# A change to a kernel

A Trainium2 kernel in Tile. Each change is traced through the code before it is run; then its result is given, and at the end why.

## The inputs

From the reference program:

~~~python
D_MODEL = 2048
BATCH = 1
SEQ = 256
DEPTH = 1
CHUNK = 64
Q_BLOCK = 128
SB_HEADS = 8
SB_HEAD_DIM = 128
D_SB = SB_HEADS * SB_HEAD_DIM
D_CONV = D_MODEL // 2
CONV_WIDTH = 31
D_FF = 4 * D_MODEL
EPS = 1e-6
IN_SPLITS = (D_SB, D_SB, D_SB, D_CONV, D_CONV, D_MODEL, D_MODEL)
D_IN = sum(IN_SPLITS)
MEM_LEN = 256
RMS_EPS = 1e-6
DN_HEAD_DIM = 128
DN_WIDTH = D_MODEL // 2
DN_HEADS = DN_WIDTH // DN_HEAD_DIM
DN_CONV = 4
DN_CHUNK = 64
RW_HEAD_DIM = 64
RW_WIDTH = D_MODEL - DN_WIDTH
RW_HEADS = RW_WIDTH // RW_HEAD_DIM
RW_DECAY_LORA = 64
RW_AAA_LORA = 64
RW_GATE_LORA = 128
RW_GN_EPS = 64e-5
DN_COLS = 4 * DN_WIDTH + 2 * DN_HEADS
RW_COLS = 3 * RW_WIDTH + RW_DECAY_LORA + RW_AAA_LORA + RW_GATE_LORA
IN_COLS = DN_COLS + RW_COLS
XA_HEADS = 4
XA_HEAD_DIM = 128
XA_WIDTH = XA_HEADS * XA_HEAD_DIM
FFN_HIDDEN = 4 * D_MODEL
_drawn_inputs = setup_inputs
def setup_inputs(seed=0):
    out = dict(first_inputs(seed))
    for name, value in second_inputs(seed + 1).items():
        if name != "x":
            out[name + "_2"] = value
    return out
def setup_inputs(seed=0):
    import zlib
    import numpy as np
    out = dict(_drawn_inputs(seed))
    spreads = {}
    factors = {'g_conv_ln': 3.865,
     'b_conv_ln': 4.654,
     'g_post_mix': 3.362,
     'g_pre_mlp': 3.772,
     'g_post_mlp': 4.06,
     'mix_norm_w_2': 4.854,
     'dn_norm_w_2': 64.0,
     'rw_w2_2': 64.0,
     'rw_a0_2': 5.393,
     'rw_a2_2': 5.964,
     'rw_k_k_2': 64.0,
     'rw_k_a_2': 8.0,
     'rw_ln_w_2': 175.908,
     'rw_ln_b_2': 200.0,
     'xa_norm_w_2': 42.911,
     'mem_norm_w_2': 43.053,
     'ffn_norm_w_2': 35.328,
     'final_norm_w_2': 21.082}
    for name, (base, spread) in spreads.items():
        noise = np.random.default_rng([zlib.crc32(name.encode()), seed]).standard_normal(out[name].shape)
        drawn = base * np.exp(spread * noise) if base else spread * noise
        out[name] = jnp.asarray(drawn.astype(out[name].dtype))
    for name, factor in factors.items():
        out[name] = (out[name] * factor).astype(out[name].dtype)
    return out
~~~

## The kernel

This version passes the check below. Parts that the changes do not touch are left out, as marked.

~~~python
from contextlib import ExitStack
import numpy as np
import concourse.bass as bass
import concourse.tile as tile
from concourse import mybir
F32 = mybir.dt.float32
F32R = mybir.dt.float32r
AF = mybir.ActivationFunctionType
ALU = mybir.AluOpType
AX = mybir.AxisListType
PSUM = bass.MemoryType.PSUM
T = 256
KT = 16
# ... lines 14 to 37 left out
def _const_arrays():
# ... lines 39 to 48 left out
    c2 = np.zeros((128, _C2W[0]), np.float32)
    c2[:, _C2["blk"]] = (j // 64) == (t // 64)
    u = np.arange(64)[None, :]
    c2[:, _C2["rwmask"]] = np.concatenate([j % 64 < u, j % 64 <= u], 1)
    r = np.ones((128, 256), np.float32)
    r[:, ::64] = 0
    c2[:, _C2["reset"]] = r
    c2[:, _C2["lev"]] = np.concatenate([((j // (2 * b)) == (t // (2 * b))) & ((j // b) != (t // b)) for b in (16, 32, 64)], 1)
# ... lines 57 to 59 left out
    c2[:, _C2["d16"]] = (j % 16) == np.arange(16)[None, :]
    return c0, c1, c2
MMC = 0.1088
PE_ENG = mybir.EngineType.PE
KAPPA = float(np.exp(-0.5))
class Flow:
    def __init__(self, tc, off):
# ... lines 67 to 73 stand in the diff
        blocked = None
        while self.chains or fill:
            live = [c for c in self.chains if c[1] is None or c[1] in self.ev]
            c = next((c for c in live if c[0] <= self.clock), None)
            if c is None and fill and (blocked is None or blocked in self.ev):
                try:
                    blocked = next(fill)
                except StopIteration:
                    fill = None
                continue
            c = c or min(live, key=lambda c: c[0])
            self.clock = max(self.clock, c[0])
            try:
                with self.tc.high_priority(self.off) if self.off else ExitStack():
                    r = next(c[2])
                c[1] = r if isinstance(r, tuple) else None
                if c[1] is None:
                    c[0] = self.clock + r
            except StopIteration:
                self.chains.remove(c)
class Counted:
    def __init__(self, eng, flow):
        self.eng, self.flow = eng, flow
    def matmul(self, ps, a, b, **k):
        n = b.free_size() if hasattr(b, "free_size") else int(np.prod(b.shape[1:]))
        self.flow.clock += n * 4 / 2400.0
        return self.eng.matmul(ps, a, b, **k)
    def transpose(self, *a):
        self.flow.clock += 0.109
        return self.eng.transpose(*a)
class Builder:
    def __init__(self, tc, d):
        self.tc, self.nc, self.d = tc, tc.nc, d
        self.te = self.nc.tensor
        self.L, self.LE, self.UN, self.OFF, self.LB = 1.6, 13.0, 2, 0, 7.0
        self.ERW, self.EDN = self.nc.gpsimd, self.nc.vector
# ... lines 110 to 130 stand in the diff
        j %= 4
        s = slice(j * 128, j * 128 + 128)
        nc = self.nc
        nc.tensor.matmul(ps, hi[:, s], act[:, 0], start=first, stop=False)
        nc.tensor.matmul(ps, hi[:, s], act[:, 1], start=False, stop=False)
        nc.tensor.matmul(ps, lo[:, s], act[:, 0], start=False, stop=last)
    def pmm(self):
        self.mmn += 1
# ... lines 139 to 171 stand in the diff
    def tmp(self, tag="t", bufs=None):
        tag, bufs = self.alias.get(tag, (tag, bufs or 1))
        return self.tp.tile([128, T], F32, tag=tag, name=tag, bufs=bufs)
    def new_acc(self, tag="acc"):
        return [self.tmp(f"{tag}{i}") for i in range(2)]
    def sq_acc(self, acc, src, i):
        nc = self.nc
        a = acc[i % 2]
        if i < 2:
            nc.scalar.activation(a, src, AF.Square)
        else:
            s = self.tmp("sq", 2)
            nc.scalar.activation(s, src, AF.Square)
            (nc.gpsimd if i % 2 else nc.vector).tensor_tensor(a, a, s, ALU.add)
    def rstd(self, acc, n, eps, tag):
        nc = self.nc
        c = self.tp.tile([128, 3, 2], F32, tag="rc", name="rc", bufs=2)
        m, y, z = c[:, 0], c[:, 1], c[:, 2]
        for i in range(2):
            ps = self.psm(2)
            for j in range(2):
                nc.tensor.matmul(ps[:, 0:1], acc[j][:, i * 128:i * 128 + 128], self.ones[:, 0:1], start=j == 0, stop=j == 1)
            nc.vector.tensor_scalar(m[:, i:i + 1], ps[:, 0:1], 1.0 / n, eps, ALU.mult, ALU.add)
        nc.scalar.activation(y, m, AF.Ln)
        nc.scalar.activation(y, y, AF.Exp, scale=-0.5)
        nc.vector.tensor_tensor(z, y, y, ALU.mult)
        nc.vector.scalar_tensor_tensor(z, z, -0.5, m, ALU.mult, ALU.mult)
        nc.vector.scalar_tensor_tensor(y, z, 1.5, y, ALU.add, ALU.mult)
        pb = self.psm(T)
        for i in range(2):
            nc.tensor.matmul(pb[:, i * 128:i * 128 + 128], y[:, i:i + 1].to_broadcast([128, 128]), self.ident, start=True, stop=True)
        r = self.rp.tile([128, T], F32, tag=tag, name=tag)
        nc.vector.tensor_copy(r, pb)
        return r
    def sigm(self, out, x):
        nc = self.nc
        nc.scalar.activation(out, x, AF.Abs)
        nc.scalar.activation(out, out, AF.Exp, scale=-1.0)
        nc.scalar.activation(out, out, AF.Ln, bias=1.0)
        nc.vector.scalar_tensor_tensor(out, x, 0.0, out, ALU.min, ALU.subtract)
        nc.scalar.activation(out, out, AF.Exp)
# ... lines 213 to 215 left out
    def vmul(self, a, b, tag="t"):
        t = self.tmp(tag)
        self.nc.vector.tensor_tensor(t, a, b, ALU.mult)
        return t
    def run(self):
        tc, nc, d = self.tc, self.nc, self.d
        self.b_raw, self.b_hi = 4, 6
        self.alias = {}
        self.pst = "sd"
        self.mmt, self.mmn = ("mm", "sa"), 0
        with ExitStack() as es:
            pool = lambda **k: es.enter_context(tc.tile_pool(**k))
# ... lines 228 to 237 stand in the diff
            self.ident, self.ones = cst[:, 0:128], cst[:, 128:256]
            nc.scalar.dma_start(self.pv, d["pv"])
            nc.scalar.dma_start(cst, d["c0"])
            with ExitStack() as s1:
                self.mix1(s1)
            with ExitStack() as s2:
                self.ffn1(s2)
            with ExitStack() as s3:
                self.mix2(s3)
            with ExitStack() as s4:
                self.xattn(s4)
            with ExitStack() as s5:
                self.ffn2(s5)
    def mem_prep(self):
        nc = self.nc
        first = not hasattr(self, "rm")
        acc = self.new_acc("mac") if first else None
        self.ma = []
        for i in range(KT):
            m = self.tmp("mem", 2)
            nc.sync.dma_start(m, self.d["mem"][i])
# ... lines 259 to 278 stand in the diff
        self.tp = pool(name="tmp", bufs=ntmp)
        return pool
    def sumsq(self, tiles):
        acc = self.new_acc()
        for i, t in enumerate(tiles):
            self.sq_acc(acc, t, i)
# ... lines 285 to 305 stand in the diff
            t = self.vmul(pa, rs, "t2")
            u = cvu.tile([128, 30 + T], F32, tag="cvu", name="u")
            nc.gpsimd.memset(u[:, 0:30], 0.0)
            nc.vector.scalar_tensor_tensor(u[:, 30:30 + T], t, B(24 + i), sb, ALU.add, ALU.mult)
            us.append(u)
        self.ln_exp_tables(sig)
        self.pst = "sm"
        osb = []
        for h in range(8):
            pq, pk, pvv = (self.proj(win(j * 8 + h), xa) for j in range(3))
            q = self.vmul(pq, rs, "q")
            nc.vector.tensor_scalar(q, q, B(h), 128.0 ** -0.5, ALU.add, ALU.mult)
            k = self.vmul(pk, rs, "k")
            nc.scalar.activation(k, k, AF.Identity, bias=B(8 + h))
            v = self.vmul(pvv, rs, "v")
            nc.scalar.activation(v, v, AF.Identity, bias=B(16 + h))
            pt = self.psm(T)
            for i in range(2):
                nc.tensor.transpose(pt[:, i * 128:i * 128 + 128], v[:, i * 128:i * 128 + 128], self.ident)
# ... lines 325 to 343 left out
            po = self.psm(T)
# ... lines 345 to 380 left out
        mean = self.tmp("mean", 1)
        nc.scalar.activation(mean, pm, AF.Copy, scale=1.0 / 1024)
# ... lines 383 to 386 left out
        for i, c in enumerate(cv):
            nc.vector.tensor_tensor(c, c, rc, ALU.mult)
            s = self.tmp("t", 2)
            nc.scalar.activation(s, c, AF.Sigmoid, bias=self.col("b_conv_ln", i), scale=self.col("g_conv_ln", i))
            nc.vector.tensor_scalar(c, c, self.col("g_conv_ln", i), self.col("b_conv_ln", i), ALU.mult, ALU.add)
            nc.gpsimd.tensor_tensor(c, c, s, ALU.mult)
            ocv.append(self.split(c))
        mg = []
        for i in range(KT):
            if i + 2 < KT:
                gate(i + 2)
            w = self.load(d["w_sc"][i])
            p1, p2 = self.pmm(), self.pmm()
            for k in range(8):
                self.mm3(p1, w, k, osb[k], k == 0, k == 7)
            for k in range(8):
                self.mm3(p2, w, 8 + k, ocv[k], k == 0, k == 7)
            g = gates.pop(i)
            for t, p in zip(g, (p1, p2)):
                nc.vector.tensor_tensor(t, t, p, ALU.mult)
            nc.gpsimd.tensor_tensor(g[0], g[0], g[1], ALU.add)
# ... lines 408 to 437 stand in the diff
            nc.scalar.activation(u, u, AF.Square)
# ... lines 439 to 449 stand in the diff
                    ps = self.pmm()
# ... lines 451 to 461 stand in the diff
        acc = self.new_acc("fac")
        def accumulate(g, i, ps):
            if g == 0:
                nc.scalar.copy(f[i], ps)
            else:
# ... lines 467 to 489 stand in the diff
        d16 = c2[:, _C2["d16"]]
        lev = c2[:, _C2["lev"]].rearrange("p (l s) -> p l s", l=3)[:, 0:nl]
        flat = lambda t, m: t[:].rearrange("p a b -> p (a b)") if m == 3 else t[:].rearrange("p a b c -> p (a b c)")
        tl = lambda shape, tag, **k: self.tp.tile([128] + shape, F32, tag=tg + tag, name=tg + tag, **k)
# ... lines 494 to 496 left out
        nc.vector.tensor_reduce(uc, dg[:].rearrange("p n (g k) -> p n k g", k=16), AX.X, ALU.add)
# ... lines 498 to 500 left out
        for q in range(2):
            ud = tl([h, 16, 16], "z", bufs=2)
            (nc.gpsimd if q else nc.vector).tensor_tensor(ud, uc[:, q * h:q * h + h].unsqueeze(2).to_broadcast([128, h, 16, 16]),
                                    d16.unsqueeze(1).unsqueeze(3).to_broadcast([128, h, 16, 16]), ALU.mult)
            uds.append(ud)
        yield 2.5
# ... lines 507 to 557 left out
    def rnorm(self, ps, scale, eps, tag):
        nc = self.nc
        r = self.tmp(tag)
        nc.scalar.activation(r, ps, AF.Ln, bias=eps, scale=scale)
        nc.scalar.activation(r, r, AF.Exp, scale=-0.5)
        return r
    def shift(self, ps, mu, out, rs):
        nc = self.nc
        p = self.tp.tile([128, T + 1], F32, tag="sp", name="sp")
        nc.gpsimd.memset(p[:, 0:1], 0.0)
        nc.vector.tensor_tensor(p[:, 1:], ps, rs, ALU.mult)
        dd = self.tmp("sd")
        nc.gpsimd.tensor_tensor(dd, p[:, 0:T], p[:, 1:], ALU.subtract)
# ... lines 571 to 574 left out
            fn(bd[s, :, h, :], s)
    @staticmethod
    def c4(ap):
# ... lines 578 to 592 stand in the diff
        self.bd = bd = {}
        for nm in ("b", "k", "v", "a0", "a1", "m0", "m1"):
            t = cp.tile([128, 4, 2, 2, 64] if nm[0] == "m" else [128, 4, 2, 64], F32, name=f"bd{nm}")
            nc.gpsimd.memset(t, 0.0)
            bd[nm] = t
        win = d["w_in2"]
# ... lines 599 to 605 stand in the diff
            self.sg = sg = cp.tile([128, T], F32, name="sg")
# ... lines 607 to 624 stand in the diff
        ps = self.pmm()
        n = len(acts)
        for k in range(n):
            self.mm3(ps, w, k, acts[k], k == 0, k == n - 1)
            self.flow.clock += 3 * MMC
# ... lines 630 to 643 stand in the diff
            fl.add(self.rwkv(i, *rw), 1.5)
            yield ("dna", i - 1)
            cs = []
            for j in range(3):
                ps = yield from self.punits(win[6 + 6 * i + j], xa)
                cs.append(self.dconv(i, j, ps, rs))
            fl.add(self.deltanet(i, *cs), 4.0)
        for h in range(8):
            yield ("dn", h)
            ps = yield from self.punits(win[51 + h], xa)
            z = self.tmp("dc0")
            nc.vector.tensor_tensor(z, ps, rs, ALU.mult)
            s = self.tmp("dsa")
            self.sigm(s, z)
            nc.gpsimd.tensor_tensor(z, z, s, ALU.mult)
            o = self.odn[h]
            nc.vector.tensor_tensor(o, o, z, ALU.mult)
    def rwkv(self, i, k, r, v):
        nc, te, c2, lw, sg, bd, fl = self.nc, self.te, self.c2, self.lw, self.sg, self.bd, self.flow
# ... lines 663 to 671 left out
        pa = self.psm(T, "sa")
# ... lines 673 to 675 left out
        nc.scalar.activation(zx, pw, AF.Identity, bias=self.col("rw_w0", i))
# ... lines 677 to 685 left out
        nc.scalar.activation(zx, pa, AF.Identity, bias=self.col("rw_a0", i))
        self.sigm(a, zx)
        kk = self.tmp("kk")
        nc.scalar.activation(kk, k, AF.Square, scale=self.col("rw_k_k", i))
        yield 2.0
        pn = self.psm(T, "sa")
        te.matmul(pn, blk, kk, start=True, stop=True)
# ... lines 693 to 695 left out
        nc.scalar.activation(sig, sig, AF.Exp, scale=-KAPPA)
        em = self.tmp("em")
        nc.scalar.activation(em, dd, AF.Exp, scale=KAPPA)
        nc.scalar.activation(dd, dd, AF.Exp, scale=-KAPPA)
# ... lines 700 to 703 left out
        nc.scalar.activation(rn, rn, AF.Exp, scale=-0.5)
# ... lines 705 to 710 left out
        nc.scalar.activation(a, a, AF.Identity, bias=self.omk[:, 0, i:i + 1], scale=self.col("rw_k_a", i))
# ... lines 712 to 718 left out
        nc.scalar.activation(k, k, AF.Copy, scale=self.col("rw_r_k", i))
# ... lines 720 to 739 left out
        pb = self.psm(T, "sa")
        te.matmul(pb, blk, k, start=True, stop=True)
# ... lines 742 to 756 left out
        for c in range(4):
# ... lines 758 to 766 left out
            sa = self.tp.tile([128, 128], F32, tag="sa", name="sa", bufs=2)
# ... lines 768 to 789 left out
        te.matmul(pm, blk, y, start=True, stop=True)
# ... lines 791 to 795 left out
        te.matmul(pvv, blk, sq, start=True, stop=True)
        rn = self.rnorm(pvv, 1.0 / 64, self.col("epsgn"), "yr")
        nc.vector.tensor_tensor(y, y, rn, ALU.mult)
        nc.scalar.activation(y, y, AF.Identity, bias=self.col("rw_ln_b", i), scale=self.col("rw_ln_w", i))
        nc.gpsimd.tensor_tensor(y, y, bon, ALU.add)
        pg = self.psm(T, "sa")
        te.matmul(pg, g2, sg, start=True, stop=True)
        nc.vector.tensor_tensor(y, y, pg, ALU.mult)
        self.orw[i] = y
    def dn_gates(self, ps, rs, cp):
        nc = self.nc
        G = cp.tile([64, T], F32, name="G")
        g = self.tmp("dz")[0:64]
        nc.gpsimd.memset(G, 0.0)
        nc.vector.tensor_tensor(g, ps[0:64], rs[0:64], ALU.mult)
        self.sigm(G[32:40], g[32:40])
        x = g[0:8]
        nc.vector.tensor_scalar(x, x, self.pv[0:8, _PV["dn_dt"]:_PV["dn_dt"] + 1], None, ALU.add)
        e = self.tmp("dsq")[0:8]
        nc.scalar.activation(e, x, AF.Abs)
        nc.scalar.activation(e, e, AF.Exp, scale=-1.0)
        nc.scalar.activation(e, e, AF.Ln, bias=1.0)
        nc.vector.scalar_tensor_tensor(e, x, 0.0, e, ALU.max, ALU.add)
        ea = cp.tile([8, 1], F32, name="ea")
        nc.scalar.activation(ea, self.pv[0:8, _PV["dn_a_log"]:_PV["dn_a_log"] + 1], AF.Exp)
        nc.vector.tensor_scalar(e, e, ea[:, 0:1], -1.0, ALU.mult, ALU.mult)
# ... lines 822 to 830 stand in the diff
        nc.vector.tensor_copy(gc[:, 1], pv[:, :, 32:40])
        nc.vector.tensor_scalar(gc[:, 2], pv[:, :, 32:40], -1.0, None, ALU.mult)
# ... lines 833 to 838 stand in the diff
        nc.gpsimd.memset(p[:, 0:3], 0.0)
        nc.vector.tensor_tensor(p[:, 3:], ps, rs, ALU.mult)
        c = self.tmp(f"dc{j}")
        w = lambda m: self.col("dn_conv", m * 24 + j * 8 + h)
        nc.scalar.activation(c, p[:, 0:T], AF.Copy, scale=w(0))
        for m in range(1, 4):
            nc.vector.scalar_tensor_tensor(c, p[:, m:m + T], w(m), c, ALU.mult, ALU.add)
        s = self.tmp("dsa")
# ... lines 847 to 849 left out
    def deltanet(self, h, q, k, v):
        nc, te, c2, fl = self.nc, self.te, self.c2, self.flow
        yield ("dn", h - 1)
        kq = self.tp.tile([128, 2, 2, 128], F32, tag="kq", name="kq")
        v2 = lambda t: t.rearrange("p (c s) -> p c s", c=2)
        for n_, (src, sc) in enumerate(((k, 1.0), (q, 128.0 ** -0.5))):
            sq = self.tmp("dsq")
# ... lines 857 to 867 left out
        for n_, src in enumerate((v[:, 0:128], v[:, 128:256], kq[:, 0, 0])):
# ... lines 869 to 882 left out
        at = self.tp.tile([128, 2, 128], F32, tag="dat", name="dat")
# ... lines 884 to 893 left out
        for c in range(2):
# ... lines 895 to 907 left out
            if c == 0:
# ... lines 909 to 915 left out
                po = self.psm(128, "sd")
                te.matmul(po, vn, at[:, 0], start=True, stop=True)
            else:
                qg = t128("dqg")
                nc.scalar.activation(qg, gb[:, 128:256], AF.Exp)
                nc.gpsimd.tensor_tensor(qg, qg, kq[:, 1, 1], ALU.mult)
                po = self.psm(128, "sd")
                te.matmul(po, S, qg, start=True, stop=False)
                te.matmul(po, vn, at[:, 1], start=False, stop=True)
            nc.scalar.copy(o[:, c * 128:c * 128 + 128], po)
            yield self.L
        sq = self.tmp("dsq")
        nc.scalar.activation(sq, o, AF.Square)
        pn = self.psm(T, "sd")
        te.matmul(pn, self.ones, sq, start=True, stop=True)
        rn = self.rnorm(pn, 1.0 / 128, self.col("eps6"), "drn")
        nc.vector.scalar_tensor_tensor(o, o, self.col("dn_norm"), rn, ALU.mult, ALU.mult)
        self.odn[h] = o
# ... lines 934 to 981 stand in the diff
    a = w.reshape(g, kt, 128, N // (128 * outs), outs, 128)
    return np.ascontiguousarray(a.transpose(0, 3, 2, 4, 1, 5)).reshape(-1, 128, outs * kt * 128)
def _cols(v):
    return v.reshape(-1, 128).T
def _host(inp):
    f = {k: np.asarray(v)[0] if k != "final_norm_w_2" else np.asarray(v) for k, v in inp.items()}
    xt = lambda a: np.ascontiguousarray(a.T).reshape(KT, 128, T)
    out = {"x": xt(f["x"]), "mem": xt(f["mem_2"])}
    out["w_in"] = _tiles(f["w_in"], 16, 1)
    out["w_sc"] = _tiles(np.concatenate([f["w_sb_out"], f["w_conv_out"]], 0), 16, 1)
    out["w_o"] = _tiles(f["w_o"], 16, 1)
    out["w_up"] = _tiles(f["w_up"], 16, 1)
    out["w_down"] = _tiles(f["w_down"], 8, 2)
    w = f["w_in_2"]
    z = lambda n: np.zeros((2048, n), np.float32)
    R = 4112
    parts = [w[:, R + 3072:R + 3200], w[:, R + 3200:R + 3328], w[:, 4096:4104], z(24), w[:, 4104:4112], z(88)]
    for i in range(8):
        for base in (1024, 0, 2048):
            parts.append(w[:, R + base + i * 128:R + base + i * 128 + 128])
        for base in (0, 1024, 2048):
            parts.append(w[:, base + i * 128:base + i * 128 + 128])
# ... lines 1004 to 1010 stand in the diff
    out["w1"] = _tiles(f["ffn_w1_2"], 16, 1)
    out["w2"] = _tiles(f["ffn_w2_2"], 8, 2)
    out["wa"] = np.concatenate([f["rw_w2_2"], f["rw_a2_2"]], 0)
    out["g2"] = np.ascontiguousarray(f["rw_g2_2"].reshape(128, 8, 128).transpose(1, 0, 2))
    pv = np.zeros((128, _PVN[0]), np.float32)
    def put(name, a):
        a = a.reshape(-1)
        n = -(-a.size // 128)
        b = np.zeros(n * 128, np.float32)
        b[:a.size] = a
        pv[:, _PV[name]:_PV[name] + n] = _cols(b)
    for name, key in [("g_pre_mix",) * 2, ("b_in",) * 2, ("w_dw",) * 2, ("b_dw",) * 2, ("g_conv_ln",) * 2, ("b_conv_ln",) * 2,
                      ("g_post_mix",) * 2, ("g_pre_mlp",) * 2, ("g_post_mlp",) * 2, ("mix_norm", "mix_norm_w_2"),
                      ("dn_conv", "dn_conv_w_2"), ("rw_w0", "rw_w0_2"), ("rw_a0", "rw_a0_2"), ("rw_k_k", "rw_k_k_2"),
                      ("rw_k_a", "rw_k_a_2"), ("rw_r_k", "rw_r_k_2"), ("rw_ln_w", "rw_ln_w_2"), ("rw_ln_b", "rw_ln_b_2"),
                      ("rw_mu", "rw_mu_2"), ("xa_norm", "xa_norm_w_2"), ("mem_norm", "mem_norm_w_2"), ("ffn_norm", "ffn_norm_w_2"),
                      ("final_norm", "final_norm_w_2"), ("dn_norm", "dn_norm_w_2"), ("dn_a_log", "dn_a_log_2"), ("dn_dt", "dn_dt_bias_2")]:
# ... lines 1028 to 1033 left out
def kernel_body(tc, d):
    Builder(tc, d).run()
def kernel(**inputs):
    import concourse.bacc as _bacc
    from concourse.bass_utils import run_bass_kernel_spmd as _run
    arrays = {f"in_{k}": v for k, v in _host(inputs).items()}
    nc = _bacc.Bacc("TRN2", target_bir_lowering=False, num_devices=1)
    d = {k[3:]: nc.dram_tensor(k, v.shape, F32, kind="ExternalInput").ap() for k, v in arrays.items()}
    d["out"] = nc.dram_tensor("out_0", (KT, 128, T), F32, kind="ExternalOutput").ap()
    with tile.TileContext(nc) as tc:
        kernel_body(tc, d)
    r = _run(nc, [arrays], core_ids=[0])
    o = r.results[0]["out_0"]
    return np.ascontiguousarray(o.reshape(2048, T).T)[None]
~~~

## The check

Each version is built for the chip and then run in the instruction-level simulator with its race detector on. The run must end, and the outputs must be finite and agree with the reference within bounds. A version can fail by a data race, a semaphore race, a deadlock, NaN or inf, wrong values, a read of memory that it has not written, or a refusal by the build. The simulator fills memory that was never written with NaN and refuses most reads of bytes that still belong to an earlier tile. Tile gives a tile its slot at its first write; tiles of one tag take their slots in the order in which the code first writes them, while other ready work may be reordered; a deadlock over slots is found when the kernel is built.

## Change 1, to the kernel above

~~~diff
--- before.py
+++ after.py
@@ -67,7 +67,7 @@
         self.tc, self.off = tc, off
         self.clock = 0.0
         self.chains = []
-        self.ev = {(n, -1) for n in ("rwa", "rwb", "rws", "dna", "dn")}
+        self.ev = {(n, -1) for n in ("rwa", "rwb", "rws", "dna")}
     def add(self, gen, lat):
         self.chains.append([self.clock + lat, None, gen])
     def run(self, fill):
@@ -110,21 +110,23 @@
     def col(self, name, i=0):
         c = _PV[name] + i
         return self.pv[:, c:c + 1]
-    def load(self, src, xs=((), ())):
-        nc = self.nc
+    def raw(self, src, i):
+        r = self.wp.tile([128, 1024], F32, tag="raw", name="raw", bufs=self.b_raw)
+        self.nc.sync.dma_start(r, src[:, i * 1024:i * 1024 + 1024])
+        return r
+    def wsplit(self, raw, j):
+        nc = self.nc
+        hi = self.wp.tile([128, 512], F32R, tag="hi", name="hi", bufs=self.b_hi)
+        lo = self.wp.tile([128, 512], F32R, tag="lo", name="lo", bufs=self.b_hi)
+        r = raw[:, j * 512:j * 512 + 512]
+        nc.scalar.copy(hi, r)
+        nc.vector.tensor_tensor(lo, r, hi[:].bitcast(F32), ALU.subtract)
+        return hi, lo
+    def load(self, src):
         w = []
         for i in range(2):
-            raw = self.wp.tile([128, 1024], F32, tag="raw", name="raw", bufs=self.b_raw)
-            nc.sync.dma_start(raw, src[:, i * 1024:i * 1024 + 1024])
-            for k in range(*xs[i]) if xs[i] else ():
-                nc.sync.dma_start(self.x[k], self.d["x"][k])
-            for j in range(2):
-                hi = self.wp.tile([128, 512], F32R, tag="hi", name="hi", bufs=self.b_hi)
-                lo = self.wp.tile([128, 512], F32R, tag="lo", name="lo", bufs=self.b_hi)
-                r = raw[:, j * 512:j * 512 + 512]
-                nc.scalar.copy(hi, r)
-                nc.vector.tensor_tensor(lo, r, hi[:].bitcast(F32), ALU.subtract)
-                w.append((hi, lo))
+            raw = self.raw(src, i)
+            w += [self.wsplit(raw, j) for j in range(2)]
         return w
     def mm3(self, ps, w, j, act, first, last):
         hi, lo = w[j // 4]
@@ -139,33 +141,51 @@
         return self.pp.tile([128, T], F32, tag=self.mmt[self.mmn % len(self.mmt)], name="mm", bufs=2)
     def psm(self, n, tag=None):
         return self.pp.tile([128, n], F32, tag=tag or self.pst, name="sm", bufs=2)
-    def proj(self, src, acts, w=None):
-        w = w or self.load(src)
+    def proj(self, src, acts):
+        w = self.load(src)
         ps = self.pmm()
         n = len(acts)
         for k in range(n):
             self.mm3(ps, w, k, acts[k], k == 0, k == n - 1)
         return ps
-    def group(self, srcs, acts):
-        ws = [self.load(s) for s in srcs]
+    def group(self, srcs, acts, hook=None):
         pss = [self.pmm() for _ in srcs]
         n = len(acts)
-        for k in range(n):
-            for w, ps in zip(ws, pss):
-                self.mm3(ps, w, k, acts[k], k == 0, k == n - 1)
+        for i in range(2):
+            raws = []
+            for c, src in enumerate(srcs):
+                raws.append(self.raw(src, i))
+                if hook:
+                    hook(i, c)
+            for j in range(2):
+                for c, ps in enumerate(pss):
+                    w = [self.wsplit(raws[c], j)]
+                    for k in range(4):
+                        a = (i * 2 + j) * 4 + k
+                        self.mm3(ps, w, k, acts[a], a == 0, a == n - 1)
         return pss
     def act(self, name="act"):
         return self.ap_.tile([128, 2, T], F32R, tag="act", name=name)
     def xtile(self, i):
         return self.per.tile([128, T], F32, tag=f"x{i}", name=f"x{i}")
     otile = xtile
-    def split(self, src):
-        a = self.act()
+    def xatile(self, i):
+        return self.xp.tile([128, 2, T], F32R, tag=f"xa{i}", name=f"xa{i}")
+    def norm(self, gname):
+        self.xa, self.nacc = [], self.new_acc("nacc")
+        self.ngain = gname
+    def norm_step(self, i):
+        self.xa.append(self.split_gain(self.x[i], self.col(self.ngain, i), self.xatile(i)))
+        self.sq_acc(self.nacc, self.x[i], i)
+    def norm_end(self):
+        self.rs = self.rstd(self.nacc, 2048.0, 1e-6, "rs")
+    def split(self, src, a=None):
+        a = a or self.act()
         self.nc.scalar.copy(a[:, 0], src)
         self.nc.vector.tensor_tensor(a[:, 1], src, a[:, 0].bitcast(F32), ALU.subtract)
         return a
-    def split_gain(self, src, g):
-        a = self.act()
+    def split_gain(self, src, g, a=None):
+        a = a or self.act()
         self.nc.scalar.activation(a[:, 0], src, AF.Copy, scale=g)
         self.nc.vector.scalar_tensor_tensor(a[:, 1], src, g, a[:, 0].bitcast(F32), ALU.mult, ALU.subtract)
         return a
@@ -228,10 +248,11 @@
             self.per = per = pool(name="per", bufs=1)
             self.wp = pool(name="wp", bufs=2)
             self.rp = pool(name="rp", bufs=1)
+            self.xp = pool(name="xp", bufs=1)
             self.pp = pool(name="pp", bufs=2, space=PSUM)
             self.dp = pool(name="dp", bufs=1, space=bass.MemoryType.DRAM)
             self.xs = [self.dp.tile([128, T], F32, name=f"xs{i}") for i in range(KT)]
-            self.kv = [self.dp.tile([128, T], F32, name=f"kv{i}") for i in range(8)]
+            self.kv = [self.dp.tile([128, T], F32, name=f"kv{i}") for i in range(4)]
             self.x = [self.xtile(i) for i in range(KT)]
             self.pv = per.tile([128, _PVN[0]], F32, name="pv")
             cst = per.tile([128, _CSN[0]], F32, name="cst")
@@ -259,20 +280,13 @@
             self.ma.append(self.split_gain(m, self.col("mem_norm", i)))
             if first:
                 self.sq_acc(acc, m, i)
+            yield
         if first:
             self.rm = self.rstd(acc, 2048.0, 1e-6, "rm")
-    def mem_chunk(self, j):
-        nc = self.nc
-        w = self.d["xa_wk"][j] if j < 4 else self.d["xa_wv"][j - 4]
-        ps = self.proj(w, self.ma)
-        t = self.vmul(ps, self.rm, "mkv")
-        if j >= 4:
-            pt = self.psm(T)
-            for i in range(2):
-                nc.tensor.transpose(pt[:, i * 128:i * 128 + 128], t[:, i * 128:i * 128 + 128], self.ident)
-            t = self.tmp("mvt")
-            nc.scalar.copy(t, pt)
-        nc.sync.dma_start(self.kv[j], t)
+        yield
+    def k_chunk(self, j):
+        t = self.vmul(self.proj(self.d["xa_wk"][j], self.ma), self.rm, "mkv")
+        self.nc.sync.dma_start(self.kv[j], t)
     def stage(self, es, nact, ntmp=2):
         pool = lambda **k: es.enter_context(self.tc.tile_pool(**k))
         self.ap_ = pool(name="act", bufs=nact)
@@ -285,21 +299,28 @@
         return acc
     def mix1(self, es):
         nc, d = self.nc, self.d
-        pool = self.stage(es, 48, 1)
+        pool = self.stage(es, 32, 1)
         c1 = pool(name="c1", bufs=1).tile([128, _C1N], F32, name="c1")
         nc.scalar.dma_start(c1, d["c1"])
         negmask, tri = c1[:, 0:384], c1[:, 384:512]
         cvu = pool(name="cvu", bufs=16)
-        self.alias = {"pac0": ("acc0", 1), "pac1": ("acc1", 1), "cacc": ("acc0", 1), "mean": ("t2", 1), "mem": ("q", 1), "mkv": ("k", 1), "mvt": ("v", 1)}
+        self.alias = {"pac0": ("acc0", 1), "pac1": ("acc1", 1), "cacc": ("acc0", 1), "mean": ("t2", 1), "mem": ("gt", 6), "mkv": ("k", 1), "nacc0": ("q", 1), "nacc1": ("v", 1)}
         win = lambda j: d["w_in"][j]
         B = lambda j: self.col("b_in", j)
-        w0 = self.load(win(32), [(0, 8), (8, 16)])
-        xa = [self.split_gain(self.x[i], self.col("g_pre_mix", i)) for i in range(KT)]
-        rs = self.rstd(self.sumsq(self.x), 2048.0, 1e-6, "rs")
+        def xload(i, c):
+            if i == 0:
+                for k in range(4 * c, 4 * c + 4):
+                    nc.sync.dma_start(self.x[k], d["x"][k])
+        self.norm("g_pre_mix")
+        for i in range(KT):
+            self.norm_step(i)
+        xa = self.xa
+        first = self.group([win(32), win(24), win(33), win(25)], xa, xload)
+        self.norm_end()
+        rs = self.rs
         us = []
         for i in range(8):
-            pb = self.proj(win(32 + i), xa, w0 if i == 0 else None)
-            pa = self.proj(win(24 + i), xa)
+            pb, pa = first[2 * i:2 * i + 2] if i < 2 else (self.proj(win(32 + i), xa), self.proj(win(24 + i), xa))
             sb = self.tmp("t", 2)
             nc.vector.tensor_tensor(sb, pb, rs, ALU.mult)
             sig = nc.scalar.activation(sb, sb, AF.Sigmoid, bias=B(32 + i))
@@ -408,30 +429,35 @@
             mg.append(self.split(g[0]))
         self.ln_exp_tables(self.last_sig)
         ys = [cvu.tile([128, 30 + T], F32, tag="cvu", name="ys")[:, 0:T] for i in range(KT)]
-        self.post(d["w_o"], mg, ys, "g_post_mix", self.mem_prep)
-        for j in range(4):
-            self.mem_chunk(j)
+        self.post(d["w_o"], mg, ys, "g_post_mix", self.mem_prep())
+        for j in range(2):
+            self.k_chunk(j)
+        self.boundary("g_pre_mlp")
     def post(self, w, acts, ys, gname, late):
         nc = self.nc
         acc = self.new_acc("pac")
-        outs = self.group([w[0], w[1]], acts)
+        outs = self.group([w[i] for i in range(4)], acts)
         for i in range(KT):
-            ps = outs[i] if i < 2 else self.proj(w[i], acts)
+            ps = outs[i] if i < 4 else self.proj(w[i], acts)
             nc.scalar.copy(ys[i], ps)
             self.sq_acc(acc, ps, i)
-            if i == 3:
-                late()
-        self.residual(acc, ys, gname)
-    def residual(self, acc, ys, gname):
-        nc = self.nc
-        r = self.rstd(acc, 2048.0, 1e-6, "rs")
+            next(late, None)
+        next(late, None)
+        self.res = (ys, gname, self.rstd(acc, 2048.0, 1e-6, "rs"))
+    def boundary(self, gname, hook=None):
+        nc = self.nc
+        ys, g, r = self.res
+        self.norm(gname)
         for i in range(KT):
             (nc.gpsimd if i % 2 else nc.vector).tensor_tensor(ys[i], ys[i], r, ALU.mult)
-            nc.vector.scalar_tensor_tensor(self.x[i], ys[i], self.col(gname, i), self.x[i], ALU.mult, ALU.add)
-    def ffn(self, w1, w2, gname, accumulate, late=None):
-        nc = self.nc
-        xa = [self.split_gain(self.x[i], self.col(gname, i)) for i in range(KT)]
-        rs = self.rstd(self.sumsq(self.x), 2048.0, 1e-6, "rs")
+            nc.vector.scalar_tensor_tensor(self.x[i], ys[i], self.col(g, i), self.x[i], ALU.mult, ALU.add)
+            if hook:
+                hook(i)
+            self.norm_step(i)
+        self.norm_end()
+    def ffn(self, w1, w2, accumulate, late=None):
+        nc = self.nc
+        xa, rs = self.xa, self.rs
         def hidden(ps):
             u = self.tmp("u")
             nc.vector.scalar_tensor_tensor(u, ps, 0.0, rs, ALU.max, ALU.mult)
@@ -439,11 +465,9 @@
             return self.split(u)
         def up(j):
             return hidden(self.proj(w1[j], xa))
-        cur = [hidden(p) for p in self.group([w1[0], w1[1], w1[2]], xa)] + [up(j) for j in range(3, 8)]
+        cur = [hidden(p) for p in self.group([w1[j] for j in range(4)], xa)] + [up(j) for j in range(4, 8)]
         for g in range(8):
             nxt = [up(8 * (g + 1) + j) for j in range(2)] if g < 7 else []
-            if g == 7 and late:
-                late()
             for jp in range(8):
                 w = self.load(w2[g * 8 + jp])
                 for o in range(2):
@@ -451,11 +475,13 @@
                     for k in range(8):
                         self.mm3(ps, w, o * 8 + k, cur[k], k == 0, k == 7)
                     accumulate(g, jp * 2 + o, ps)
+                    if late and g == 7:
+                        next(late)
             if g < 7:
                 cur = nxt + [up(8 * (g + 1) + j) for j in range(2, 8)]
     def ffn1(self, es):
         nc = self.nc
-        pool = self.stage(es, 36)
+        pool = self.stage(es, 28)
         self.alias = {}
         fp = pool(name="fp", bufs=1)
         f = [fp.tile([128, T], F32, name=f"f{i}") for i in range(KT)]
@@ -467,23 +493,29 @@
                 nc.vector.tensor_tensor(f[i], f[i], ps, ALU.add)
             if g == 7:
                 self.sq_acc(acc, f[i], i)
-        self.ffn(self.d["w_up"], self.d["w_down"], "g_pre_mlp", accumulate, self.mem_prep)
-        self.residual(acc, f, "g_post_mlp")
-        for j in range(4, 8):
-            self.mem_chunk(j)
+        self.ffn(self.d["w_up"], self.d["w_down"], accumulate, self.mem_prep())
+        self.res = (f, "g_post_mlp", self.rstd(acc, 2048.0, 1e-6, "rs"))
+        for j in range(2, 4):
+            self.k_chunk(j)
+        self.boundary("mix_norm", lambda i: nc.sync.dma_start(self.xs[i], self.x[i]))
     def ffn2(self, es):
         nc = self.nc
-        self.stage(es, 36)
+        self.stage(es, 24)
+        xg = es.enter_context(self.tc.tile_pool(name="xg", bufs=1))
+        gs = []
         acc = self.new_acc("fac")
         def accumulate(g, i, ps):
             nc.vector.tensor_tensor(self.x[i], self.x[i], ps, ALU.add)
             if g == 7:
                 self.sq_acc(acc, self.x[i], i)
-        self.ffn(self.d["w1"], self.d["w2"], "ffn_norm", accumulate)
+                t = xg.tile([128, T], F32, name=f"xg{i}")
+                nc.scalar.activation(t, self.x[i], AF.Copy, scale=self.col("final_norm", i))
+                gs.append(t)
+        self.ffn(self.d["w1"], self.d["w2"], accumulate)
         r = self.rstd(acc, 2048.0, 1e-6, "rs")
         for i in range(KT):
-            nc.vector.scalar_tensor_tensor(self.x[i], self.x[i], self.col("final_norm", i), r, ALU.mult, ALU.mult)
-            (nc.sync if i % 2 else nc.scalar).dma_start(self.d["out"][i], self.x[i])
+            (nc.gpsimd if i % 3 == 2 else nc.vector).tensor_tensor(gs[i], gs[i], r, ALU.mult)
+            (nc.sync if i % 2 else nc.scalar).dma_start(self.d["out"][i], gs[i])
     def inverse(self, mt, n, nl, tg, P, eng, out):
         nc, te, c2 = self.nc, self.te, self.c2
         b16 = c2[:, _C2["b16"]]
@@ -578,15 +610,12 @@
         return ap.rearrange("p (c s) -> p c s", c=4)
     def mix2(self, es):
         nc, d = self.nc, self.d
-        pool = self.stage(es, 16, 1)
+        pool = self.stage(es, 1, 1)
         self.alias = {"acc0": ("irx", 2), "acc1": ("irz", 2), "sq": ("irx", 2), "dz": ("yq", 1)}
         cp = pool(name="c2", bufs=1)
         self.c2 = c2 = cp.tile([128, _C2W[0]], F32, name="c2")
         nc.scalar.dma_start(c2, d["c2"])
-        xa = [self.split_gain(self.x[i], self.col("mix_norm", i)) for i in range(KT)]
-        rs = self.rstd(self.sumsq(self.x), 2048.0, 1e-6, "rs")
-        for i in range(KT):
-            nc.sync.dma_start(self.xs[i], self.x[i])
+        xa, rs = self.xa, self.rs
         self.omk = cp.tile([128, 1, 8], F32, name="omk")
         pvs = lambda n: self.pv[:, _PV[n]:_PV[n] + 8]
         nc.vector.tensor_scalar(self.omk[:, 0], pvs("rw_k_a"), -1.0, 1.0, ALU.mult, ALU.add)
@@ -599,7 +628,10 @@
         self.mmt = ("mm",)
         with ExitStack() as ms:
             ms.enter_context(self.tc.manual_schedule(engines={PE_ENG}))
-            pl, pg = self.group([win[0], win[1]], xa)
+            self.flow = fl = Flow(self.tc, self.OFF)
+            self.mmt = ("mm", "sa")
+            pl, pg, pd, self.pk0 = self.group([win[i] for i in range(4)], xa)
+            self.mmt = ("mm",)
             self.lw = lw = cp.tile([128, T], F32, name="lw")
             self.shift(pl, self.col("rw_mu", 24), lw, rs)
             self.ln_exp_tables(nc.scalar.activation(lw[0:64], lw[0:64], AF.Tanh))
@@ -607,18 +639,19 @@
             sx = self.tmp("dsq")
             self.shift(pg, self.col("rw_mu", 25), sx, rs)
             self.sigm(sg, sx)
-            self.flow = fl = Flow(self.tc, self.OFF)
             self.te = Counted(nc.tensor, fl)
             self.orw, self.odn = [None] * 8, [None] * 8
-            fl.run(self.fill(win, xa, rs, cp))
+            fl.run(self.fill(win, xa, rs, pd, cp))
             self.mmt = ("mm", "sa")
-        acts = [self.split(o) for o in self.orw + self.odn]
+        acts = []
+        for o in self.orw[:7] + self.odn[:7] + self.orw[7:] + self.odn[7:]:
+            acts.append(self.split(o, self.xatile(len(acts))))
         self.x = [self.xtile(i) for i in range(KT)]
         for i in range(KT):
             nc.sync.dma_start(self.x[i], self.xs[i])
-        outs = self.group([d["w_out"][0], d["w_out"][1]], acts)
+        outs = self.group([d["w_out"][i] for i in range(4)], acts)
         for i in range(KT):
-            ps = outs[i] if i < 2 else self.proj(d["w_out"][i], acts)
+            ps = outs[i] if i < 4 else self.proj(d["w_out"][i], acts)
             nc.vector.tensor_tensor(self.x[i], self.x[i], ps, ALU.add)
     def punits(self, src, acts):
         w = self.load(src)
@@ -630,14 +663,14 @@
             if k % self.UN == self.UN - 1:
                 yield None
         return ps
-    def fill(self, win, xa, rs, cp):
+    def fill(self, win, xa, rs, pd, cp):
         nc, fl = self.nc, self.flow
-        self.dn_gates((yield from self.punits(win[2], xa)), rs, cp)
+        fl.add(self.dn_gates(pd, rs, cp), 0.0)
         for i in range(8):
             yield ("rwa", i - 1)
             rw = []
             for n_, (tag, mu) in enumerate((("rk", 8 + i), ("rr", i), ("rv", 16 + i))):
-                ps = yield from self.punits(win[3 + 6 * i + n_], xa)
+                ps = self.pk0 if i + n_ == 0 else (yield from self.punits(win[3 + 6 * i + n_], xa))
                 t = self.tmp(tag)
                 self.shift(ps, self.col("rw_mu", mu), t, rs)
                 rw.append(t)
@@ -822,9 +855,10 @@
         for i in range(2):
             s = slice(i * 128, i * 128 + 128)
             nc.vector.tensor_tensor_scan(G[0:8, s], self.ones[0:8], e[:, s], 0.0, ALU.mult, ALU.add)
-        pt = self.psm(128)
+        yield 4.0
+        pt = self.psm(128, "sd")
         for i in range(2):
-            nc.tensor.transpose(pt[:, i * 64:i * 64 + 64], G[:, i * 128:i * 128 + 128], self.ident[0:64, 0:64])
+            self.te.transpose(pt[:, i * 64:i * 64 + 64], G[:, i * 128:i * 128 + 128], self.ident[0:64, 0:64])
         gc = cp.tile([128, 4, 2, 8], F32, name="gc")
         pv = pt[:].rearrange("p (i x) -> p i x", i=2)
         nc.vector.tensor_copy(gc[:, 0], pv[:, :, 0:8])
@@ -833,6 +867,7 @@
         nc.scalar.activation(gc[:, 3], gc[:, 0], AF.Exp)
         nc.vector.tensor_scalar(gc[:, 3], gc[:, 3], -1.0, None, ALU.mult)
         self.G, self.gc = G, gc
+        self.flow.ev.add(("dn", -1))
     def dconv(self, h, j, ps, rs):
         nc = self.nc
         p = self.tp.tile([128, T + 3], F32, tag="dp", name="dp")
@@ -934,48 +969,86 @@
         fl.ev.add(("dn", h))
     def xattn(self, es):
         nc, d = self.nc, self.d
-        pool = self.stage(es, 38)
+        pool = self.stage(es, 20)
         self.alias = {}
         mp = pool(name="mp", bufs=1)
-        ks, vs = [], []
-        for j in range(8):
+        self.ks = []
+        for j in range(4):
             t = mp.tile([128, T], F32, name=f"kv{j}")
             nc.sync.dma_start(t, self.kv[j])
-            (ks if j < 4 else vs).append(t)
-        xa = [self.split_gain(self.x[i], self.col("xa_norm", i)) for i in range(KT)]
-        rs = self.rstd(self.sumsq(self.x), 2048.0, 1e-6, "rs")
-        acts = []
-        first = self.group([d["xa_wq"][0], d["xa_wq"][1]], xa)
+            self.ks.append(t)
+        for _ in self.mem_prep():
+            pass
+        self.norm("xa_norm")
+        for i in range(KT):
+            self.norm_step(i)
+        self.oacts = [None] * 4
+        self.vs = [mp.tile([128, T], F32, name=f"vs{j}") for j in range(4)]
+        with ExitStack() as ms:
+            ms.enter_context(self.tc.manual_schedule(engines={PE_ENG}))
+            self.mmt = ("mm", "sa")
+            pq = self.group([d["xa_wq"][h] for h in range(4)], self.xa)
+            self.norm_end()
+            self.mmt = ("mm",)
+            self.flow = fl = Flow(self.tc, self.OFF)
+            self.te = Counted(nc.tensor, fl)
+            for h in range(4):
+                fl.add(self.head(h, self.vmul(pq[h], self.rs, f"q{h}")), 2.0 + h)
+            fl.run(self.vfill())
+            self.mmt = ("mm", "sa")
+            self.norm("ffn_norm")
+            for c in range(4):
+                w = self.load(d["xa_wo"][c])
+                pss = [self.pmm() for _ in range(4)]
+                for k0, k1 in ((0, 3), (3, 4)) if c == 0 else ((0, 4),):
+                    for o in range(4):
+                        for k in range(k0, k1):
+                            self.mm3(pss[o], w, o * 4 + k, self.oacts[k], k == 0, k == 3)
+                for o in range(4):
+                    i = c * 4 + o
+                    nc.vector.tensor_tensor(self.x[i], self.x[i], pss[o], ALU.add)
+                    self.norm_step(i)
+        self.norm_end()
+    def vfill(self):
+        for j in range(4):
+            ps = yield from self.punits(self.d["xa_wv"][j], self.ma)
+            self.flow.add(self.vtrans(j, self.vmul(ps, self.rm, "mkv")), 1.5)
+    def vtrans(self, j, t):
+        pt = self.psm(T, "sa")
+        for i in range(2):
+            self.te.transpose(pt[:, i * 128:i * 128 + 128], t[:, i * 128:i * 128 + 128], self.ident)
+        self.nc.scalar.copy(self.vs[j], pt)
+        self.flow.ev.add(("v", j))
+        return
+        yield
+    def head(self, h, q):
+        nc, te = self.nc, self.te
         sc = 128.0 ** -0.5
-        for h in range(4):
-            q = self.vmul(first[h] if h < 2 else self.proj(d["xa_wq"][h], xa), rs, "q")
-            pT = self.psm(512)
-            for i in range(2):
-                p = self.psm(T)
-                nc.tensor.matmul(p, q[:, i * 128:i * 128 + 128], ks[h], start=True, stop=True)
-                mx = self.tp.tile([128, 4], F32, tag="mx", name="mx", bufs=2)
-                nc.vector.reduce_max(mx[:, 0:1], p, AX.X)
-                nc.vector.tensor_scalar(mx[:, 1:2], mx[:, 0:1], -sc, None, ALU.mult)
-                e = self.tmp("e")
-                nc.scalar.activation(e, p, AF.Exp, bias=mx[:, 1:2], scale=sc, accum_out=mx[:, 2:3])
-                nc.vector.reciprocal(mx[:, 3:4], mx[:, 2:3])
-                nc.vector.tensor_scalar(e, e, mx[:, 3:4], None, ALU.mult)
-                for m in range(2):
-                    nc.tensor.transpose(pT[:, m * 256 + i * 128:m * 256 + i * 128 + 128], e[:, m * 128:m * 128 + 128], self.ident)
-            pr = self.tp.tile([128, 512], F32, tag="pr", name="pr")
-            nc.scalar.copy(pr, pT)
-            po = self.psm(T)
+        es = []
+        for i in range(2):
+            p = self.psm(T, "sm")
+            te.matmul(p, q[:, i * 128:i * 128 + 128], self.ks[h], start=True, stop=True)
+            mx = self.tp.tile([128, 4], F32, tag="mx", name="mx", bufs=4)
+            nc.vector.reduce_max(mx[:, 0:1], p, AX.X)
+            nc.vector.tensor_scalar(mx[:, 1:2], mx[:, 0:1], -sc, None, ALU.mult)
+            e = self.tmp("e", 4)
+            nc.scalar.activation(e, p, AF.Exp, bias=mx[:, 1:2], scale=sc, accum_out=mx[:, 2:3])
+            nc.vector.reciprocal(mx[:, 3:4], mx[:, 2:3])
+            nc.vector.tensor_scalar(e, e, mx[:, 3:4], None, ALU.mult)
+            es.append(e)
+        yield 4.0
+        pT = self.psm(512, "sd")
+        for i in range(2):
             for m in range(2):
-                nc.tensor.matmul(po, vs[h][:, m * 128:m * 128 + 128], pr[:, m * 256:m * 256 + 256], start=m == 0, stop=m == 1)
-            acts.append(self.split(po))
-        for c in range(4):
-            w = self.load(d["xa_wo"][c])
-            for o in range(4):
-                ps = self.pmm()
-                for k in range(4):
-                    self.mm3(ps, w, o * 4 + k, acts[k], k == 0, k == 3)
-                i = c * 4 + o
-                nc.vector.tensor_tensor(self.x[i], self.x[i], ps, ALU.add)
+                te.transpose(pT[:, m * 256 + i * 128:m * 256 + i * 128 + 128], es[i][:, m * 128:m * 128 + 128], self.ident)
+        pr = self.tp.tile([128, 512], F32, tag="pr", name="pr", bufs=4)
+        nc.scalar.copy(pr, pT)
+        yield ("v", h)
+        yield 1.5
+        po = self.psm(T, "sd")
+        for m in range(2):
+            te.matmul(po, self.vs[h][:, m * 128:m * 128 + 128], pr[:, m * 256:m * 256 + 256], start=m == 0, stop=m == 1)
+        self.oacts[h] = self.split(po)
 def _tiles(w, kt, outs):
     K, N = w.shape
     g = K // (128 * kt)
@@ -1004,7 +1077,7 @@
     parts.append(w[:, 3072:4096])
     out["w_in2"] = _tiles(np.concatenate(parts, 1), 16, 1)
     wo = f["w_out_2"]
-    out["w_out"] = _tiles(np.concatenate([wo[1024:], wo[:1024]], 0), 16, 1)
+    out["w_out"] = _tiles(np.concatenate([wo[1024:1920], wo[:896], wo[1920:], wo[896:1024]], 0), 16, 1)
     for n in ("xa_wq", "xa_wk", "xa_wv"):
         out[n] = _tiles(f[n + "_2"], 16, 1)
     out["xa_wo"] = _tiles(f["xa_wo_2"], 4, 4)
~~~

### Trace

1. Hunks in order.
- `ev` loses `("dn", -1)`; `dn_gates` adds it later.
- `load` splits into `raw` (tag `raw`, 4 slots) and `wsplit` (`hi`/`lo`, 6 slots). The `xs` argument, which issued the DMA into `self.x[k]`, goes away.
- `group` allocates its PSUM tiles first, goes by half `i` and source `c`, and calls `hook(i, c)` after each raw DMA.
- New: `xatile` (pool `xp`, tags `xa0..15`), `norm`, `norm_step`, `norm_end`.
- `kv` shrinks to 4; `mem_prep` becomes a generator; `mem_chunk` becomes `k_chunk`.
- `mix1`: 32 act slots, new aliases, `xload`, a group of four.
- `post`, `boundary`, `ffn`, `ffn1` and `ffn2` are rewired; `xg` tiles are new.
- `mix2`: group of four, `pd` and `pk0`, acts in `xatile`, reordered `w_out`.
- `dn_gates` becomes a chain.
- `xattn` becomes a Flow of `head`, `vfill` and `vtrans` chains.

2. `("dn", -1)`. Does something wait on it for ever? `deltanet(0)` yields `("dn", -1)`, and `fl.add(self.dn_gates(pd, rs, cp), 0.0)` is the first act of `fill`. The chain runs at once, yields 4.0, resumes and ends with `self.flow.ev.add(("dn", -1))`. The event arrives.

3. `group` with four sources. `pmm` alternates `mm`, `sa`, `mm`, `sa`, two slots each, so four banks. Four raws fill the four slots; for i=1 the next four wait on `wsplit` readers of i=0, which precede them. Index `a = (i*2+j)*4+k` gives 0..3, then 4..7, and last 15, so `start` falls only at 0 and `stop` at n-1=15. With a one-pair list `w`, `mm3` takes `w[j // 4]` with j=k<4, element 0. Two sources share no bank, so no `start` clears another's bits.

4. Who writes `self.x[k]` before the first `norm_step`? `run` creates `self.x = [self.xtile(i) ...]` with no DMA in the printed lines; its later DMAs fill `self.pv` and `cst`. Before the change, `self.load(win(32), [(0, 8), (8, 16)])` issued all sixteen x DMAs and only then came `split_gain`. Now `mix1` writes:
   `self.norm("g_pre_mix")`
   `for i in range(KT): self.norm_step(i)`
   `first = self.group([...], xa, xload)`
   The only x DMA left is inside `xload`, which is merely defined above and called from `group`.

5. First trip, i=0: `norm_step(0)` emits `nc.scalar.activation(a[:, 0], src, AF.Copy, scale=g)` with src = x[0], then a VectorE subtraction, then `sq_acc` with a Square of x[0]. No write of x[0] has been traced. Middle trip, i=8: same, x[8] unwritten. Last, i=15: x[15] unwritten. Then `group` with i=0, c=0 calls `xload(0, 0)` and issues DMAs for x[0..3]; c=3 covers x[12..15]. All sixteen writes follow all reads in trace order. Tile derives dependencies from that order, so a DMA can only be ordered behind the reads and never ahead. The reads see memory never written, and the tile has no slot yet, since the slot comes at the first write.

6. Could the hook have fed `norm_step` some other way? `xload` contains only the DMA, and `norm_step` has no load. The omitted lines around the pools are shown in the diff for lines 228 to 237 and hold no x DMA. The fault stands.

7. `mem_prep` trip counts. `post` calls `next(late, None)` sixteen times plus once; the seventeenth computes `rm`. `ffn` calls `next(late)` at g=7, 8*2=16 times, and there are seventeen yields, so no StopIteration. Act slots in `mix1`: osb 8 + ocv 8 + mg 16 = 32; `ma` then takes the 16 of osb/ocv, whose readers are earlier. `ffn1`: cur 8 + ma 16 = 24 under 28.

8. `boundary`: r (tag `rs`, one slot) is last read in the loop, and `norm_end` writes the next `rs` after it. `nacc0/1` alias `q` and `v` in `mix1`; the heads are over by then.

9. `w_out`: acts are orw 0..6, odn 0..6, orw 7, odn 7. Rows wo[1024:1920] are 7*128=896 rows, then wo[:896], wo[1920:], wo[896:1024]. They match. `xatile` in `mix2` reuses tags whose last readers are the z projections, earlier.

10. `xattn` chains: slots of `e`. Heads are due at 2, 3, 4, 5. `vfill` moves the clock 0.653 per yield, to 2.611, where head 0 runs two matmuls (+0.427 each) to 3.464 and re-arms for 7.464. Head 1 (3.0) runs to 4.317, head 2 (4.0) to 5.171, head 3 (5.0) to 6.024. So all four first segments stand before any transpose on the manually ordered PE.

11. That is eight `e` tiles on four slots, and eight `p` tiles on two `sm` slots. The fifth `e` activation needs the first `e` freed by head 0's transposes. The seventh `p` matmul needs the fifth `p`, which that activation reads. The transposes come after the eighth `p` matmul in PE order. That closes a cycle, provided PE order is kept as written: a second fault, a slot deadlock.

12. Rest of `xattn`: act 16 `ma` + 4 `oacts` = 20. `mkv` has one slot; `vtrans` is due at +1.5 against 5.2 for the next projection, so it is emitted earlier. `pT` of 512 fp32 is 2 KiB, one bank. In `ffn2`, GpSimd works on SBUF tiles `gs` and `r`, no PSUM, which is legal.

13. Weighing. Two faults. The x read happens in the very first compute of `mix1`, while the program is traced, on every schedule. The `e` cycle lies in `xattn` and would be found when slots are scheduled. The x read is met first, so the forecast is a read of never-written memory, with the slot deadlock as the alternative should the builder let the read through.

Verdict before the run: it reads memory that it has not written, or goes out of bounds (chance of passing: 2 in 100).

### Result

The version deadlocked.

~~~text
DeadlockException: Deadlock detected!
Tile hi_29668 (needed by I-29670, InstTensorCopy from kernel.py::122) is waiting for a slot of tag 'hi' (without tag= or offset=, a tile's tag is its name) of pool 'wp' (bufs=6); all of that tag's slots are held by hi_29426, hi_29430, hi_29580, hi_29584, hi_29590, hi_29594.
Tile raw_29840 (needed by I-29841, InstDMACopy from kernel.py::115) is waiting for a slot of tag 'raw' (without tag= or offset=, a tile's tag is its name) of pool 'wp' (bufs=4); all of that tag's slots are held by raw_29666, raw_29676, raw_29747, raw_29757.
Tile sm_29513 (needed by I-29514, InstMatmult from kernel.py::100) is waiting for a slot of tag 'sm' (without tag= or offset=, a tile's tag is its name) of pool 'pp' (bufs=2); all of that tag's slots are held by sm_29495, sm_29504.
Tile e_29500 (needed by I-29501, InstActivation from kernel.py::1035) is waiting for a slot of tag 'e' (without tag= or offset=, a tile's tag is its name) of pool 'tmp' (bufs=4); all of that tag's slots are held by e_29464, e_29473, e_29482, e_29491.
If the tiles on a line above must be live at the same time, raise bufs= for their tag or give some of them another tag.
  line 1116, in kernel: with tile.TileContext(nc) as tc:
~~~

## Trying a fix

Steps 10 and 11 found it: the held `e_29464`, `e_29473`, `e_29482`, `e_29491` await transposes queued behind `sm_29513`'s matmul; the `hi` and `raw` waits follow. Eight slots cover four heads times two. Steps 4 and 5 name the other fault, the unloaded x, mended in `xload`.

~~~diff
--- before.py
+++ after.py
@@ -151,5 +151,4 @@
     def group(self, srcs, acts, hook=None):
         pss = [self.pmm() for _ in srcs]
-        n = len(acts)
         for i in range(2):
             raws = []
@@ -163,5 +162,5 @@
                     for k in range(4):
                         a = (i * 2 + j) * 4 + k
-                        self.mm3(ps, w, k, acts[a], a == 0, a == n - 1)
+                        self.mm3(ps, w, k, acts[a], a == 0, a == len(acts) - 1)
         return pss
     def act(self, name="act"):
@@ -312,7 +311,6 @@
                 for k in range(4 * c, 4 * c + 4):
                     nc.sync.dma_start(self.x[k], d["x"][k])
+                    self.norm_step(k)
         self.norm("g_pre_mix")
-        for i in range(KT):
-            self.norm_step(i)
         xa = self.xa
         first = self.group([win(32), win(24), win(33), win(25)], xa, xload)
@@ -1032,5 +1030,5 @@
             nc.vector.reduce_max(mx[:, 0:1], p, AX.X)
             nc.vector.tensor_scalar(mx[:, 1:2], mx[:, 0:1], -sc, None, ALU.mult)
-            e = self.tmp("e", 4)
+            e = self.tmp("e", 8)
             nc.scalar.activation(e, p, AF.Exp, bias=mx[:, 1:2], scale=sc, accum_out=mx[:, 2:3])
             nc.vector.reciprocal(mx[:, 3:4], mx[:, 2:3])
~~~

All eight `e` tiles can be live before head 0's transposes, so the `sm` slots drain. The list `xa` is filled by the four hook calls at i=0, before the first `mm3`, and its length is read only then. Four more `e` tiles add 4 KiB per partition, likely within the space. The risk is a further fault in `xattn` or `ffn2` that the deadlock hid. Chance of passing: 77 in 100.

The patched version passed the check.

The run confirms that both mends together pass the check; the patched version was not run on a chip. The patch cures the fault and adds no order between heads. It gives up 4 KiB per partition, and the first `group` call of `mix1` now relies on `xload` to fill `acts`; the calls without a hook still pass a full list. Starting the heads further apart would be another place to mend, which was not run. No run tested the `xload` hunks alone, so their need rests on the printed lines.

## Why change 1 failed

The deciding rule is that a slot is freed only after its tile's readers, and that the tensor engine under `manual_schedule(engines={PE_ENG})` keeps its written order. The message shows the four held `e` slots. The check's text says that tiles of one tag are first written in code order, and the kept order of the tensor engine is inferred from the `manual_schedule` line and the waits in the message. Before the change, each head issued the transposes of each `e` before making the next.

The second fault has its own rule: a read traced before a tile's first write cannot be ordered after it. Formerly `load` issued the x DMAs before the first `split_gain`.

On a chip. The build stops while the instructions are being ordered, so no program exists and nothing reaches a chip.

The trace in hindsight. Step 13 went wrong in ranking the read of `self.x` first because it is met "while the program is traced". It assumed without checking that being traced first means being reported first. The check's own text would have shown otherwise: a slot deadlock "is found when the kernel is built", whereas the NaN fill acts when the simulator runs. The message made no complaint about x and points at `with tile.TileContext(nc) as tc:`.

The fault of steps 4 to 6 still follows from the printed lines, but how it would have been reported was not run. The patched version does not have it: `xload` issues each DMA into `self.x[k]` and then calls `self.norm_step(k)`.

To carry over. When chains interleave on a manually ordered engine, count the tiles of each tag made before the first instruction that frees one, using the flow's clock. When two faults are found, rank a slot deadlock of the build ahead of a fault that only the simulator's run can meet, and mend both.
